# A change to a kernel

A Trainium2 kernel in raw Bass. Each change is traced through the code before it is run; then its result is given, and at the end why.

## The inputs

From the reference program:

~~~python
D_MODEL = 1024
BATCH = 1
SEQ = 512
DEPTH = 2
DEC_BATCH = 8
DEC_SEQ = 16
PAST_LEN = 512
CHUNK = 64
MIX_WIDTH = D_MODEL
RET_HEADS = 4
RET_HEAD_DIM = 64
RET_WIDTH = RET_HEADS * RET_HEAD_DIM
FOX_HEADS = 8
FOX_HEAD_DIM = 64
FOX_WIDTH = FOX_HEADS * FOX_HEAD_DIM
CONV_DIM = MIX_WIDTH - RET_WIDTH - FOX_WIDTH
CONV_W = 3
FFN_CONV_W = 3
D_FF = 256 * ((8 * D_MODEL // 3 + 255) // 256)
FOX_QBLOCK = 128
ROPE_BASE = 10000.0
NORM_EPS = 1e-6
PROJ_SIZES = (RET_WIDTH,) * 4 + (FOX_WIDTH,) * 3 + (FOX_HEADS,) + (CONV_DIM,) * 3
PROJ_DIM = sum(PROJ_SIZES)
kernel_name = "hybrid_streaming_retention_fox_conv"
_drawn_inputs = setup_inputs
def setup_inputs(seed: int = 0) -> dict:
    key = jax.random.key(seed)
    ks = jax.random.split(key, 24)
    f32 = jnp.float32
    nrm = lambda k, shape, sc: jax.random.normal(k, shape, f32) * sc
    return {
        "x_prompt": nrm(ks[0], (BATCH, SEQ, D_MODEL), 1.0),
        "x_sample": nrm(ks[1], (DEC_BATCH, DEC_SEQ, D_MODEL), 1.0),
        "cache_fox_k": nrm(ks[2], (DEPTH, DEC_BATCH, PAST_LEN, FOX_HEADS, FOX_HEAD_DIM), 1.0),
        "cache_fox_v": nrm(ks[3], (DEPTH, DEC_BATCH, PAST_LEN, FOX_HEADS, FOX_HEAD_DIM), 1.0),
        "cache_fox_logf": jax.nn.log_sigmoid(jax.random.uniform(ks[4], (DEPTH, DEC_BATCH, PAST_LEN, FOX_HEADS), f32, 1.0, 6.0)),
        "state_ret": nrm(ks[5], (DEPTH, DEC_BATCH, RET_HEADS, RET_HEAD_DIM, RET_HEAD_DIM), 0.3),
        "state_conv": nrm(ks[6], (DEPTH, DEC_BATCH, CONV_W - 1, CONV_DIM), 1.0),
        "state_ffn_conv": nrm(ks[7], (DEPTH, DEC_BATCH, FFN_CONV_W - 1, D_FF), 1.0),
        "norm_mix": 1.0 + nrm(ks[8], (DEPTH, D_MODEL), 0.02),
        "w_in": nrm(ks[9], (DEPTH, D_MODEL, PROJ_DIM), D_MODEL ** -0.5),
        "ret_gn_gain": 1.0 + nrm(ks[10], (DEPTH, RET_WIDTH), 0.02),
        "fox_q_gain": 1.0 + nrm(ks[11], (DEPTH, FOX_HEADS, FOX_HEAD_DIM), 0.02),
        "fox_k_gain": 1.0 + nrm(ks[12], (DEPTH, FOX_HEADS, FOX_HEAD_DIM), 0.02),
        "fox_f_bias": jax.random.uniform(ks[13], (DEPTH, FOX_HEADS), f32, 1.0, 6.0),
        "conv_w": nrm(ks[14], (DEPTH, CONV_W, CONV_DIM), CONV_W ** -0.5),
        "w_out": nrm(ks[15], (DEPTH, MIX_WIDTH, D_MODEL), MIX_WIDTH ** -0.5),
        "norm_ffn": 1.0 + nrm(ks[16], (DEPTH, D_MODEL), 0.02),
        "w_gate": nrm(ks[17], (DEPTH, D_MODEL, D_FF), D_MODEL ** -0.5),
        "w_up": nrm(ks[18], (DEPTH, D_MODEL, D_FF), D_MODEL ** -0.5),
        "ffn_conv_w": nrm(ks[19], (DEPTH, FFN_CONV_W, D_FF), FFN_CONV_W ** -0.5),
        "w_down": nrm(ks[20], (DEPTH, D_FF, D_MODEL), D_FF ** -0.5),
    }
def setup_inputs(seed=0):
    import zlib
    import numpy as np
    out = dict(_drawn_inputs(seed))
    spreads = {}
    factors = {'ret_gn_gain': 6.532, 'fox_q_gain': 8.0, 'fox_k_gain': 2.873}
    for name, (base, spread) in spreads.items():
        noise = np.random.default_rng([zlib.crc32(name.encode()), seed]).standard_normal(out[name].shape)
        drawn = base * np.exp(spread * noise) if base else spread * noise
        out[name] = __import__('jax').numpy.asarray(drawn.astype(out[name].dtype))
    for name, factor in factors.items():
        out[name] = (out[name] * factor).astype(out[name].dtype)
    return out
~~~

## The kernel

This version passes the check below. Parts that the changes do not touch are left out, as marked.

~~~python
from contextlib import ExitStack
import numpy as np
import concourse.bass as bass
from concourse import mybir
F32 = mybir.dt.float32
F32R = mybir.dt.float32r
BF16 = mybir.dt.bfloat16
ACT = mybir.ActivationFunctionType
ALU = mybir.AluOpType
X = mybir.AxisListType.X
P = 128
D = 1024
KT = D // P
SEQ, NB, NS, PAST = 512, 8, 16, 512
NTOK = SEQ + NB * NS
TT = NTOK // P
# ... lines 17 to 21 left out
DFF = 2816
PAIRS = DFF // 256
# ... lines 24 to 27 left out
HALF = NTOK // 2
# ... lines 29 to 31 left out
NLAST = 2 + NB * 2
NCT = 2 + DFF // P
NEG = -1e30
SLOTS = 3
FL, CC, CH, CB, WO, G0 = 4, 22, 24, 26, 28, 36
C0 = 2
SLABS = G0 + 4 + 6 * (PAIRS - 1) + 2
LOOP0 = G0 + 4
DLAST = SLABS - 2
EV = 16
EV_LAST = LOOP0 + EV * (PAIRS - 1)
# ... lines 43 to 89 left out
class Banks:
# ... lines 91 to 101 left out
        for _, bank in jobs:
            per[bank] += 1
        self.per = per
        for key, bank in jobs:
# ... lines 106 to 110 left out
        bank, before, per = self.jobs[key]
        v = l * self.n[bank] + (before + 1)
        return v if per is None else v + it * per[bank]
    def bank(self, key):
        return self.jobs[key][0]
    def wait_room(self, eng, key, l, it=None):
        eng.wait_ge(self.free[self.bank(key)], self.count(key, l, it))
    def wait_full_before(self, eng, key, l, it=None):
        eng.wait_ge(self.full[self.bank(key)], self.count(key, l, it) - 1)
    def wait_full(self, eng, key, l, it=None):
        eng.wait_ge(self.full[self.bank(key)], self.count(key, l, it))
    def wait_taken(self, eng, key, l, it=None):
        eng.wait_ge(self.free[self.bank(key)], self.count(key, l, it) + 1)
    def wait_all_taken(self, eng, keys, l):
        last = {self.bank(key): key for key in sorted(keys, key=lambda key: self.jobs[key][1])}
        for key in last.values():
# ... lines 127 to 141 left out
    o = 0
    for qb in qbs:
        yield qb, o, P * (qb + 1)
        o += P * (qb + 1)
def fox_stat(n, i, par):
    hp, j = divmod(n, 3)
# ... lines 148 to 153 stand in the diff
        ("c2", "S4", "B22"), ("a4", "A22", "T4"))
WINO_BANKS = {"g": {"a": 0, "b": 1, "c": 2}, "u": {"a": 3, "b": 2, "c": 1}}
WINO_OUT = {"a1": (0, 0), "b1": (0, 0), "c1": (1, 1), "a3": (1, 1), "a2": (0, 1), "c2": (0, 1), "a4": (1, 0)}
WINO_SUMS = (("S1", 1), ("S2", 2), ("S3", 4), ("S4", 5))
RING = (2, 3, 4, 5, 6, 7, 8, 0, 1)
def wino_event(kind, i):
# ... lines 160 to 171 left out
    if 1 <= n <= NB:
        jobs += [(("pt", n - 1), 6), (("so", n - 1), 5)]
    if n >= 1:
        jobs.append((("po", n), 7))
    return jobs
# ... lines 177 to 183 stand in the diff
        for g in range(2):
            j(("hT", 0, t, g), (2 * t + g) % 3)
    cb = chunk_banks()
    def chunk(c):
        for t in range(TT):
# ... lines 189 to 199 left out
    for n, (hp, jb) in enumerate(ret_units()):
# ... lines 201 to 224 left out
    for n, (hp, qbs) in enumerate(fox_units()):
# ... lines 226 to 229 left out
    for n, (hp, qbs) in enumerate(fox_units()):
# ... lines 231 to 239 left out
    for t in range(TT):
        for g in range(2):
            j(("hT", 1, t, g), 4 + (2 * t + g) % 4)
    for i in range(4):
        j(("g", "pro", i // 2, i % 2), i)
    for i in range(4):
# ... lines 246 to 252 stand in the diff
    return [(0, HALF, 0)] if half == 0 else [(0, SEQ - HALF, HALF), (SEQ - HALF, HALF, None)]
def build(nc, a):
    with ExitStack() as ctx:
        sems = {}
        def sem(name):
            sems[name] = ctx.enter_context(nc.semaphore(name))
            return sems[name]
        bank = [ctx.enter_context(nc.psum_tensor(f"bank{i}", [P, 512], F32)) for i in range(8)]
        B = Banks([sem(f"full{i}") for i in range(8)], [sem(f"free{i}") for i in range(8)])
# ... lines 262 to 292 left out
        hhi = own("hhi", [P, KT, NTOK], F32R)
        hlo = own("hlo", [P, KT, NTOK], F32R)
        taps = own("taps", [P, NCT, NTAP])
        last = own("last", [P, NCT, NLAST])
# ... lines 297 to 309 left out
        (fqg, fkg, gng, t2f, qbd) = region(
            [("fqg", [P, FW], F32), ("fkg", [P, FW], F32), ("gng", [P, RW], F32)],
            [("t2f", [P, 4, HALF], F32)],
# ... lines 313 to 317 left out
        (fqT, fkT, fv, h11, h12, guhi, gulo, gact, t2h, t2l, s1, s2) = region(
            [("fqT", [P, 4, NTOK], F32), ("fkT", [P, 4, NTOK], F32), ("fv", [P, TT, FW], F32)],
            [("h11", [P, 4, HALF], F32), ("h12", [P, 4, HALF], F32)],
            [("guhi", [P, 2, NTOK], F32R), ("gulo", [P, 2, NTOK], F32R), ("gact", [P, 2, NY], F32),
             ("t2h", [P, 4, HALF], F32R), ("t2l", [P, 4, HALF], F32R), ("s1", [P, 512], F32), ("s2", [P, 512], F32)])
        (gs, t4h) = region([("gs", [P, TT, RW], F32)], [("t4h", [P, 4, HALF], F32R)])
        (rT, kw, rv, decp, decs, s0, kb, kT, vb, _, pTf, _, ycv, rows, gpad, gu, _, lrows, t4l, s3, s4, _, _, _, h21, h22,
         _, _, _, xhi, xlo) = region(
# ... lines 326 to 331 left out
            [("gpad", [P, 2, PADDED], F32), ("gu", [P, 2, NTOK], F32), ("gap", [P, 512], F32),
             ("lrows", [NLAST, CW + DFF], F32), ("t4l", [P, 4, HALF], F32R), ("s3", [P, 512], F32), ("s4", [P, 512], F32)],
            [("by_gpad", [P, 2, PADDED], F32), ("by_gu", [P, 2, NTOK], F32), ("by_gap", [P, 512], F32),
             ("h21", [P, 4, HALF], F32), ("h22", [P, 4, HALF], F32)],
            [("by_gpad2", [P, 2, PADDED], F32), ("by_gu2", [P, 2, NTOK], F32), ("by_gap2", [P, 512], F32),
             ("xhi", [P, 3, 512], F32R), ("xlo", [P, 3, 512], F32R)])
        (upad, ccs, t3h, t3l, kbo, flr, vm, gnd, gnsq, _, roT, lc, lcd, lexp, nct) = region(
            [("upad", [P, 2, PADDED], F32), ("ccs", [P, 2, NTOK], F32)],
            [("t3h", [P, 4, HALF], F32R), ("t3l", [P, 4, HALF], F32R)],
# ... lines 341 to 347 left out
        (xn, t1h, t1l, tA, n2, n1, ptr, rso, qw, pf, ps, pTs, ob) = region(
            [("xn", [P, 2, D], F32)],
            [("t1h", [P, 4, HALF], F32R), ("t1l", [P, 4, HALF], F32R)],
# ... lines 351 to 358 left out
        t_full = {"T1": h11, "T2": t2f, "T3": h12, "T4": h21}
        t_hi_lo = {"B11": (hhi[:, 0:4, 0:HALF], hlo[:, 0:4, 0:HALF]), "B21": (hhi[:, 4:8, 0:HALF], hlo[:, 4:8, 0:HALF]),
                   "B22": (hhi[:, 4:8, HALF:], hlo[:, 4:8, HALF:]), "T1": (t1h, t1l), "T2": (t2h, t2l),
                   "T3": (t3h, t3l), "T4": (t4h, t4l)}
        def part(hi, s):
            main, extra = (whi, xhi) if hi else (wlo, xlo)
# ... lines 365 to 403 left out
        h_hi = sem("h_hi")
# ... lines 405 to 426 left out
        fss = sem("fss")
        frs = sem("frs")
        fn_ready = sem("fn_ready")
        k_stored = [sem(f"k_stored{i}") for i in range(2)]
        stores = sem("stores")
# ... lines 432 to 437 stand in the diff
        q_ready = sem("q_ready")
        smax = sem("smax")
        u_last = sem("u_last")
        gpad_hist = sem("gpad_hist")
        gconv = sem("gconv")
        gsilu = sem("gsilu")
        gu_hi = sem("gu_hi")
        gu_ready = sem("gu_ready")
        glast = sem("glast")
        t_sum = sem("t_sum")
        t_hi = sem("t_hi")
# ... lines 449 to 454 stand in the diff
        def mark(first, n, key):
            for s_ in range(first, first + n - 1):
                used_index[s_] = len(used_index)
            final[first + n - 1] = key
        mark(0, 4, ("c", 0, TT - 1))
# ... lines 460 to 466 left out
        mark(G0, 2, ("g", "pro", 1, 1))
        mark(G0 + 2, 2, ("u", "pro", 1, 1))
# ... lines 469 to 485 left out
        LOADS = [UNTIL_LOOP[s] + PER_TURN[s] * (PAIRS - 1) + (s > 0) for s in range(SLOTS)]
# ... lines 487 to 489 left out
        def wait_loaded_loop(eng, j, l, it):
            if j == 5:
                eng.wait_ge(up1_in, it * 16 + 16 * (l * (PAIRS - 1) + 1))
# ... lines 493 to 495 left out
        def nth(n, l, more=1):
            return l * EVENTS + (n if n < DLAST else EV_LAST + n - DLAST) + more
# ... lines 498 to 501 left out
        def nth_sum(kind, i, l, it):
            return it * 8 + (l * 8 * (PAIRS - 1) + (0 if kind == "g" else 4) + i + 1)
# ... lines 504 to 507 left out
        def forget_part(n, lo_):
            k = 4 * (n - FL)
            return wfl[:, k:k + 4, lo_, :]
# ... lines 511 to 520 left out
        def _(sp):
# ... lines 522 to 533 left out
            def slab_src(n, l):
# ... lines 535 to 543 left out
                if n < G0:
                    c, i = divmod(n - WO, 4)
                    return w_tile(a["w_out"], l, 2 * i, 2, 512 * c, 512)
                w, i = (a["w_gate"], n - G0) if n < G0 + 2 else (a["w_up"], n - G0 - 2)
# ... lines 548 to 551 left out
            def down_src(l, it, c):
                v = a["w_down"][bass.ds(l, 1), bass.ds(it * 256, 256) if it is not None else
                                slice((PAIRS - 1) * 256, DFF), :]
# ... lines 555 to 574 left out
            for l in range(DEPTH):
# ... lines 576 to 660 left out
                def ffn_loads(it, further):
                    for j, e in ((3, 4), (4, 6)):
                        load(LOOP0 + j, l, ffn_src(j, it), (e, it))
                    for j, e in ((2, 7), (0, 8), (1, 13)) if further else ():
                        load(LOOP0 + j, l, ffn_src(j, it + 1), (e, it))
                    if further:
# ... lines 667 to 677 left out
                with sp.Fori(0, PAIRS - 2) as it:
                    ffn_loads(it, True)
                ffn_loads(PAIRS - 2, False)
                for c, e in ((0, 8), (1, 13)):
                    load(DLAST + c, l, down_src(l, None, c), (e, PAIRS - 2))
                if l + 1 < DEPTH:
                    B.wait_full(sp, ("g", "loop", "a4"), l, PAIRS - 2)
                    apart(sp)
                    wait_lo(sp, 15, l, PAIRS - 2)
                    apart(sp)
                    first_loads(l + 1, l + 1)
                for g in range(2, 6):
                    B.wait_taken(sp, ("last", g), l)
                    apart(sp)
                sp.wait_ge(gu_ready, l * PAIRS + PAIRS)
                apart(sp)
                for k_, (p_, s_), c0, c1 in ((0, ("p_conv", "s_conv"), 0, CW), (1, ("p_ffn", "s_ffn"), CW, CW + DFF)):
                    sp.dma_start(a[p_][bass.ds(l, 1)].rearrange("o b w c -> (o b w) c"), lrows[0:2, c0:c1]).then_inc(stores, 16)
                    sp.dma_start(a[s_][bass.ds(l, 1)].rearrange("o b w c -> (o b w) c"), lrows[2:18, c0:c1]).then_inc(stores, 16)
# ... lines 697 to 710 left out
        def _(pool):
# ... lines 712 to 724 left out
            def norm(which, l):
                for t in range(TT):
                    pool.wait_ge(sumsq, l * (2 * TT) + which * TT + t + 1)
                    apart(pool)
                    rsqrt(SS + t, VAR + t, RS + t, 1, 1.0 / D, rstd)
            for l in range(DEPTH):
                norm(0, l)
# ... lines 732 to 773 left out
                for ft in range(2):
                    pool.tensor_copy(last[:, ft, 0:2], upad[:, ft, SEQ:SEQ + 2])
                    pool.tensor_copy(last[:, ft, 2:18].rearrange("p (b w) -> p b w", b=NB),
# ... lines 777 to 798 left out
                norm(1, l)
# ... lines 800 to 809 left out
                def ffn_last(c):
                    for f in range(2):
                        lp = last[:, bass.ds(c + f, 1), :] if not isinstance(c, int) else last[:, c + f:c + f + 1, :]
# ... lines 813 to 833 left out
                pool.wait_ge(gconv, l * (2 * PAIRS) + 2)
                apart(pool)
                ffn_last(2)
                def ffn_side(it, further):
                    ffn_pads(it * 2 + 4)
                    weight_sums("u", it, it)
                    pool.wait_ge(gconv, it * 2 + (l * (2 * PAIRS) + 4))
                    apart(pool)
                    ffn_last(it * 2 + 4)
                    if further:
                        weight_sums("g", it + 1, it)
                with pool.Fori(0, PAIRS - 2) as it:
                    ffn_side(it, True)
                ffn_side(PAIRS - 2, False)
        @block.scalar
        def _(act):
            split_to = [0]
            def split(n, l):
                wait_loaded(act, n, l)
                if n in (FL, FL + 1):
                    act.activation(forget_part(n, 0), forget_raw(n), ACT.Copy).then_inc(hi_split, 1)
                    return
                act.activation(whi[:, slot(n), 0:width(n)], raw[:, slot(n), 0:width(n)], ACT.Copy).then_inc(hi_split, 1)
            def upto(n, l):
                while split_to[0] <= n:
                    if split_to[0] >= SLOTS or l == 0:
                        wait_used(act, split_to[0] - SLOTS, l)
                    elif split_to[0] == 0:
                        B.wait_full(act, ("u", "loop", "a4"), l - 1, PAIRS - 2)
                    else:
                        B.wait_full(act, ("d", "end", split_to[0] - 1, TT - 1), l - 1)
                    split(split_to[0], l)
                    split_to[0] += 1
            def part_hi(kind, i, l, it):
# ... lines 868 to 874 left out
                act.activation(by_k(part(True, wino_block(kind, i))), src, ACT.Copy).then_inc(hi_split, 1)
# ... lines 876 to 887 left out
            def down_hi(c, l, it):
                wait_loaded_loop(act, 2 + c, l, it)
                act.activation(whi[:, c, :], raw[:, slot(LOOP0 + 2 + c), :], ACT.Copy).then_inc(hi_split, 1)
            def norm(which, l, splits):
                def rounded(t):
                    for g in range(2):
                        B.wait_full(act, ("hT", which, t, g), l)
# ... lines 895 to 900 stand in the diff
                        upto(1, l)
                    if t < TT:
                        act.wait_ge(x_in[t], 16)
                        act.wait_ge(x_done, l * (2 * TT) + (which * TT + TT + t + 1))
                        if t >= 2:
                            B.wait_full(act, ("hT", which, t - 2, 1), l)
                        act.activation(xn[:, t % 2, :], x[:, t, :], ACT.Square, accum_out=col(SS + t)).then_inc(sumsq, 1)
                    if t > 1 or t == 1 and (l > 0 or which > 0):
# ... lines 909 to 914 stand in the diff
                split_to[0] = 0
                def evac(key, out, l, it=None, view=None):
                    B.wait_full(act, key, l, it)
                    src = bank[B.bank(key)][:, :] if view is None else view(bank[B.bank(key)])
                    act.activation(out, src, ACT.Copy).then_inc(B.free[B.bank(key)], 1)
                def quad(b):
                    return b[:, :].rearrange("p (c n) -> p c n", c=4)
                norm(0, l, {0: 0, 1: 2} if l == 0 else {0: 0, 2: 1, 3: 2})
# ... lines 923 to 927 left out
                for half in range(2):
                    evac(("fl", half), flr[:, half * HALF:(half + 1) * HALF], l, view=lambda b: b[0:2 * FH, 0:HALF])
                upto(C0 + 6, l)
                def silu_tile(t):
# ... lines 932 to 934 left out
                    act.activation(rv[:, t, :], bk[:, 0:256], ACT.Copy).then_inc(B.free[B.bank(("c", 1, t))], 1)
                def turned(name, dst, n, l):
                    for t in range(TT):
                        if name == "rt" and t == TT - 1:
                            for t_ in range(2):
                                silu_tile(t_)
# ... lines 941 to 978 left out
                act.activation(ncp[0:104, :], bank[B.bank("cs")][0:104, :], ACT.Copy, scale=-1.0).then_inc(nct_ready, 1)
                B.wait_full(act, "cc", l)
                bk = bank[B.bank("cc")]
                act.activation(ncc[0:64, :], bk[0:64, :], ACT.Copy, scale=-1.0)
                act.activation(nct[64:128, :], bk[64:128, :], ACT.Copy, scale=-1.0).then_inc(nct_ready, 1)
                act.wait_ge(wcn_ready, l + 1)
                act.activation(ncn[0:64, :], wcn[0:64, :], ACT.Copy)
                act.activation(wcnh[64:128, :], wcn[64:128, :], ACT.Copy).then_inc(nct_ready, 1)
                upto(k_ + 4, l)
                act.wait_ge(nc_ready, l + 1)
                for i in range(4):
                    ft, half = i // 2, i % 2
                    evac(("cc_", ft, half), ccs[:, ft, half * HALF:(half + 1) * HALF], l, view=lambda b: b[:, 0:HALF])
# ... lines 992 to 994 left out
                def tokens_hi(g):
                    w_ = 256 if g < 2 else P
                    B.wait_full(act, ("orT", g), l)
                    act.activation(hhi[:, 0:2, 256 * g:256 * g + w_],
                                   bank[B.bank(("orT", g))][:, :].rearrange("p (r c) -> p r c", r=2)[:, :, 0:w_],
                                   ACT.Copy).then_inc(cat_hi, 1)
                for n in range(NU + 3):
# ... lines 1002 to 1014 left out
                    if n < NU:
                        hp, qbs = units[n]
                        act.wait_ge(nmax, l * NU + n + 1)
                        for par in range(2):
                            key = ("fs", n, par)
                            for i, (qb, o, N) in enumerate(fox_offsets(qbs)):
# ... lines 1021 to 1024 left out
                        if n == 5:
                            B.wait_taken(act, ("cb_", 1, 1), l)
                            act.activation(hhi[:, 6:8, :], oc[:, :, :], ACT.Copy).then_inc(cat_hi, 1)
# ... lines 1028 to 1031 left out
                    if n >= 3 and n % 3 == 2:
                        key = ("fo", n // 3 - 1)
                        B.wait_full(act, key, l)
                        act.activation(hhi[:, 1 + n // 3, 0:SEQ], bank[B.bank(key)][:, :], ACT.Copy).then_inc(cat_hi, 1)
                def step(n):
# ... lines 1037 to 1041 left out
                    if n < NB:
                        act.wait_ge(smax, l * NB + n + 1)
                        o = SB + 8 * (n % 2)
                        for key, c0, n_, acc in ((("ss", n), 0, 512, 3), (("sn", n), 512, P, 4)):
                            act.activation(ps[:, n % 2, c0:c0 + n_], bank[B.bank(key)][:, 0:n_], ACT.Exp, bias=col(o + 2),
                                           accum_out=col(o + acc)).then_inc(B.free[B.bank(key)], 1)
                for n in range(STEPS):
                    step(n)
# ... lines 1050 to 1056 stand in the diff
                        B.wait_full(act, key, l)
                        for c0, c1, t0 in token_pieces(half):
                            src = bank[B.bank(key)][:, c0:c1]
                            if t0 is None:
                                ins = act.activation(gpad[:, ft, 2 + SEQ:].rearrange("p (b s) -> p b s", b=NB)[:, :, 2:],
                                                     src.rearrange("p (b s) -> p b s", b=NB), ACT.Copy)
                            else:
                                ins = act.activation(gpad[:, ft, 2 + t0:2 + t0 + c1 - c0], src, ACT.Copy)
# ... lines 1065 to 1069 left out
                def t_high(i):
                    name = f"T{i}"
                    act.wait_ge(t_sum, l * 4 + i)
                    act.activation(t_hi_lo[name][0][:, :, :], t_full[name][:, :, :], ACT.Copy).then_inc(t_hi, 1)
                def first_tap(ft, nth_):
                    act.wait_ge(gpad_hist, nth_ + (l * PAIRS + 1))
                    act.activation(gact[:, ft, 0:NY], gpad[:, ft, 0:NY], ACT.Copy,
# ... lines 1077 to 1080 left out
                upto(G0 + 3, l)
# ... lines 1082 to 1088 left out
                for i in range(4):
                    if i == 2:
                        wait_used(act, G0 + 2, l)
                    part_hi("g", i, l, 0)
                silu(l * (2 * PAIRS))
# ... lines 1094 to 1098 left out
                def copied(kind, name, it):
# ... lines 1100 to 1102 left out
                    for c0, c1, t0 in token_pieces(half):
                        src = bank[B.bank(key)][:, c0:c1]
                        if t0 is None:
                            out = (gpad[:, ft, 2 + SEQ:].rearrange("p (b s) -> p b s", b=NB)[:, :, 2:] if kind == "g"
                                   else gu[:, ft, SEQ:].rearrange("p (b s) -> p b s", b=NB))
                            ins = act.activation(out, src.rearrange("p (b s) -> p b s", b=NB), ACT.Copy)
                        else:
                            out = gpad[:, ft, 2 + t0:2 + t0 + c1 - c0] if kind == "g" else gu[:, ft, t0:t0 + c1 - c0]
                            ins = act.activation(out, src, ACT.Copy)
                    ins.then_inc(B.free[B.bank(key)], 1)
                def pair(it, further):
                    act.wait_ge(glast, it + (l * PAIRS + 1))
                    copied("g", "a1", it)
                    act.wait_ge(gu_done, it + (l * PAIRS + 1))
                    act.activation(guhi[:, :, :], gu[:, :, :], ACT.Copy).then_inc(gu_hi, 1)
# ... lines 1118 to 1129 left out
                    silu(it * 2 + (l * (2 * PAIRS) + 2), [0])
                    up_hi(5, l, it)
                    silu(it * 2 + (l * (2 * PAIRS) + 2), [1])
                    up_hi(6, l, it)
                    if further:
# ... lines 1135 to 1145 left out
                    else:
                        copied("u", "a1", it)
                        copied("u", "c1", it)
                        B.wait_full(act, ("u", "loop", "a2"), l, it)
                        split(DLAST, l)
                        copied("u", "a2", it)
                        B.wait_full(act, ("u", "loop", "a3"), l, it)
                        split(DLAST + 1, l)
# ... lines 1154 to 1161 stand in the diff
                                   ACT.Copy).then_inc(B.free[B.bank(("last", g))], 1)
        @block.vector
        def _(dve):
            split_to = [0]
            def split(n, l):
                dve.wait_ge(hi_split, nth(n, l))
                if n in (FL, FL + 1):
                    dve.tensor_tensor(forget_part(n, 1), forget_raw(n), forget_part(n, 0).bitcast(F32),
                                      ALU.subtract).then_inc(lo_split, 1)
                    return
                s_, w_ = slot(n), width(n)
                dve.tensor_tensor(wlo[:, s_, 0:w_], raw[:, s_, 0:w_], whi[:, s_, 0:w_].bitcast(F32),
                                  ALU.subtract).then_inc(lo_split, 1)
            def upto(n, l):
                while split_to[0] <= n:
                    split(split_to[0], l)
# ... lines 1178 to 1189 left out
            def lo(out, full_, hi):
                return dve.tensor_tensor(out, full_, hi.bitcast(F32), ALU.subtract)
            def norm(which, l, splits, before=lambda t: None):
                def remainder(t):
                    for g in range(2):
                        key = ("hT", which, t, g)
                        dve.wait_ge(h_hi, l * (4 * TT) + which * (2 * TT) + 2 * t + g + 1)
                        lo(hlo[:, 4 * g:4 * g + 4, t * P:(t + 1) * P],
                           bank[B.bank(key)][:, :].rearrange("p (k n) -> p k n", k=4),
                           hhi[:, 4 * g:4 * g + 4, t * P:(t + 1) * P]).then_inc(B.free[B.bank(key)], 1)
                for t in range(TT + 1):
                    before(t)
                    if l == 0 and which == 0 and t == 1:
                        remainder(0)
                        upto(1, l)
                    if t < TT:
                        if t == 0:
                            dve.wait_ge(gains_in, l * 32 + 16 * (which + 1))
                        dve.wait_ge(rstd, l * (2 * TT) + which * TT + t + 1)
                        dve.scalar_tensor_tensor(out=xn[:, t % 2, :], in0=x[:, t, :], scalar=col(RS + t), in1=gains[:, :],
                                                 op0=ALU.mult, op1=ALU.mult).then_inc(xn_ready, 1)
                    if t > 1 or t == 1 and (l > 0 or which > 0):
                        remainder(t - 1)
                    if t in splits:
                        upto(splits[t], l)
            def heads(ap, n=FH):
                return ap.rearrange("p (h d) -> p h d", h=n)
            def add_last(t, l):
                for c in range(2):
                    key = ("d", "end", c, t)
# ... lines 1220 to 1232 left out
            for l in range(DEPTH):
                split_to[0] = 0
                def complete_last(t):
                    for t_ in (0, 1) if t == 0 else range(t + 1, min(t + 2, TT)):
                        add_last(t_, l - 1)
                if l == 0:
                    norm(0, l, {0: 0, 1: 2})
                else:
                    norm(0, l, {0: 0, 2: 1, 3: 2}, complete_last)
# ... lines 1242 to 1286 left out
                for n, (hp, jb) in enumerate(ret_units()):
# ... lines 1288 to 1428 left out
                lo(ncn[64:128, :], wcn[64:128, :], wcnh[64:128, :]).then_inc(nc_ready, 1)
# ... lines 1430 to 1432 left out
                def mul_bank(out_of, key, other):
                    ft, half = key[-2:]
                    for c0, c1, t0 in token_pieces(half):
                        src = bank[B.bank(key)][:, c0:c1]
                        t1 = None if t0 is None else t0 + c1 - c0
# ... lines 1438 to 1469 left out
                def fox_max(n):
                    for par in range(2):
                        B.wait_full(dve, ("fs", n, par), l)
                        for i, (qb, o, N) in enumerate(fox_offsets(units[n][1])):
# ... lines 1474 to 1476 left out
                def fox_scale(m):
# ... lines 1478 to 1483 left out
                    for par in range(2):
                        for i, (qb, o, N) in enumerate(fox_offsets(qbs)):
# ... lines 1486 to 1492 left out
                def heads_lo(hp):
                    key = ("fo", hp)
                    dve.wait_ge(cat_hi, l * HIS + (2 + hp if hp < 3 else 8))
                    lo(hlo[:, 2 + hp, 0:SEQ], bank[B.bank(key)][:, :],
                       hhi[:, 2 + hp, 0:SEQ]).then_inc(B.free[B.bank(key)], 1)
                def tokens_lo(g):
# ... lines 1499 to 1501 left out
                    lo(hlo[:, 0:2, 256 * g:256 * g + w_], bank[B.bank(key)][:, :].rearrange("p (r c) -> p r c", r=2)[:, :, 0:w_],
                       hhi[:, 0:2, 256 * g:256 * g + w_]).then_inc(B.free[B.bank(key)], 1)
# ... lines 1504 to 1514 left out
                for n in range(2, NU + 3):
# ... lines 1516 to 1521 left out
                    if n == 6:
                        dve.wait_ge(cat_hi, l * HIS + 1)
                        lo(hlo[:, 6:8, :], oc[:, :, :], hhi[:, 6:8, :]).then_inc(cat_lo, 1)
# ... lines 1525 to 1574 left out
                lo(hlo[:, 2:6, SEQ:], os_[:, :, :], hhi[:, 2:6, SEQ:]).then_inc(cat_lo, 1)
# ... lines 1576 to 1581 left out
                    add(("wo", 0, t), 0, t)
                    if t == 1:
                        upto(WO + 6, l)
                upto(WO + 7, l)
                def complete(t):
                    for t_ in (0, 1) if t == 0 else range(t + 1, min(t + 2, TT)):
# ... lines 1588 to 1594 stand in the diff
                    hi, lo_ = t_hi_lo[f"T{i}"]
                    lo(lo_[:, :, :], t_full[f"T{i}"][:, :, :], hi[:, :, :]).then_inc(t_lo, 1)
                def other_taps(ft, nth_):
                    dve.wait_ge(tap_first, nth_ * 2 + (l * 2 * PAIRS + ft + 1))
                    for j in (1, 2):
                        ins = dve.scalar_tensor_tensor(out=gact[:, ft, :], in0=gpad[:, ft, j:j + NY], scalar=ftap[:, ft, j:j + 1],
                                                       in1=gact[:, ft, :], op0=ALU.mult, op1=ALU.add)
# ... lines 1602 to 1633 stand in the diff
                    part_lo("g", i, l, 0)
                dve.drain()
                dve.wait_ge(gsilu, l * (2 * PAIRS) + 2)
                for i in range(4):
                    key = ("u", "pro", i // 2, i % 2)
                    B.wait_full(dve, key, l)
                    mul_bank(plain(gu), key, conv_out(gact)).then_inc(B.free[B.bank(key)], 1)
                dve.drain().then_inc(gu_done, 1)
                down_lo(0, l, 0)
                def added(kind, name, it):
                    key = (kind, "loop", name)
                    ft, half = WINO_OUT[name]
                    out_of = in_padded(gpad) if kind == "g" else plain(gu)
                    B.wait_full(dve, key, l, it)
                    for c0, c1, t0 in token_pieces(half):
                        src = bank[B.bank(key)][:, c0:c1]
                        t1 = None if t0 is None else t0 + c1 - c0
                        out = out_of(ft, t0, t1)
# ... lines 1652 to 1658 stand in the diff
                    B.wait_taken(dve, ("g", "loop", "a1"), l, it)
                    added("g", "b1", it)
                    part_lo("u", 1, l, it)
                    B.wait_taken(dve, ("g", "loop", "c1"), l, it)
                    added("g", "a3", it)
                    part_lo("u", 2, l, it)
# ... lines 1665 to 1667 left out
                    other_taps(0, it + 1)
# ... lines 1669 to 1674 left out
                    other_taps(1, it + 1)
# ... lines 1676 to 1680 left out
                        down_add(n)
                    dve.drain()
                    def gate_lo(i):
                        if further:
                            part_lo("g", i, l, it + 1)
                    for i in range(3):
# ... lines 1687 to 1692 stand in the diff
                    gate_lo(4)
                    B.wait_taken(dve, ("u", "loop", "a2"), l, it)
                    added("u", "c2", it)
                    gate_lo(5)
                    dve.drain()
                    dve.wait_ge(gsilu, it * 2 + (l * (2 * PAIRS) + 4))
                    for out_of, in_of, ft, t0, t1 in ((plain(gu), conv_out(gact), 0, 0, SEQ),
                                                      (plain(gu), conv_out(gact), 1, HALF, SEQ),
# ... lines 1701 to 1706 stand in the diff
                    dve.tensor_tensor(gu[:, 1, 0:HALF], bank[B.bank(key)][:, 0:HALF], gact[:, 1, 0:HALF],
                                      ALU.mult).then_inc(B.free[B.bank(key)], 1)
# ... lines 1709 to 1722 stand in the diff
        @block.tensor
        def _(pe):
            ident = K("ident")
            identb = maskb[:, 0:P]
            def mm(out, lhsT, rhs, start, stop):
# ... lines 1728 to 1736 left out
            def wait_h(which, l, t):
                for g in range(2):
                    B.wait_taken(pe, ("hT", which, t, g), l)
            def tm_slab(n, i, last_, acts, nk, kbase, keys, l, tiles=range(TT)):
                ready(n, l)
                s_ = slot(n)
                hi, lo_ = acts
                for t in tiles:
# ... lines 1745 to 1747 left out
                    for k in range(nk):
                        ts = slice(t * P, t * P + P)
                        ins = mm3(out, hi[:, kbase + k, ts], lo_[:, kbase + k, ts], whi[:, s_, 512 * k:512 * k + 512],
# ... lines 1751 to 1755 left out
            def fm_job(n0, keys, l, parts=(0, 1)):
                for i in parts:
                    ready(n0 + i, l)
                    s_ = slot(n0 + i)
                    for key in keys:
                        ft, half = key[-2:]
                        out = bank[B.bank(key)][:, 0:HALF]
                        if i == 0:
                            B.wait_room(pe, key, l)
                        for k in range(4):
                            ws = slice(256 * k + P * ft, 256 * k + P * ft + P)
                            ts = slice(half * HALF, half * HALF + HALF)
                            ins = mm3(out, whi[:, s_, ws], wlo[:, s_, ws], hhi[:, 4 * i + k, ts], hlo[:, 4 * i + k, ts],
# ... lines 1769 to 1775 left out
                if parts[0][1].shape[0] < P:
                    apart(pe)
                for dst, src in parts:
                    ins = pe.transpose(dst, src, ident[0:src.shape[0], 0:src.shape[0]])
                fill(ins, key)
# ... lines 1781 to 1786 stand in the diff
                        transposes(key, [(bk[:, k * P:k * P + P], xn[:, t % 2, (4 * g + k) * P:(4 * g + k + 1) * P])
                                         for k in range(4)], l)
                    after(t)
            def turn(name, src, t, l):
                key = (name, t)
                bk = bank[B.bank(key)]
                transposes(key, [(bk[:, k * P:k * P + P], src[:, k * P:k * P + P]) for k in range(4)], l)
            def down_end(t, l):
                for c in range(2):
                    tm_slab(DLAST + c, 0, True, (guhi, gulo), 2, 0, [("d", "end", c, t_) for t_ in range(TT)], l, tiles=[t])
            def chunk0(i, l, tiles=range(TT)):
                tm_slab(i, i, i == 3, (hhi, hlo), 2, 2 * i, [("c", 0, t) for t in range(TT)], l, tiles=tiles)
            def chunk(c, l, name, ready_):
                for i, t0, t1, t in CHUNK_PARTS:
                    tm_slab(C0 + 4 * c + i, i, i == 3, (hhi, hlo), 2, 2 * i, [("c", c, t_) for t_ in range(TT)], l,
# ... lines 1802 to 1808 left out
            for l in range(DEPTH):
                def first_slabs(t):
                    if l > 0 and t < 2:
                        down_end(3 + t, l - 1)
                    for t_ in ((0,) if l == 0 else ()) if t == 0 else () if t == 1 else (0, 1) if l > 0 and t == 2 else (t - 1,):
                        wait_h(0, l, t_)
                        for i in range(2):
                            chunk0(i, l, [t_])
                norm(0, l, first_slabs)
# ... lines 1818 to 1825 left out
                for half in range(2):
                    key = ("fl", half)
                    B.wait_room(pe, key, l)
                    ts = slice(half * HALF, half * HALF + HALF)
                    for k in range(KT):
                        for h_ in (hhi, hlo):
                            ins = mm(bank[B.bank(key)][0:2 * FH, 0:HALF], wfl[:, k, :, :].rearrange("p s n -> p (s n)"),
                                     h_[:, k, ts], k == 0 and h_ is hhi, k == KT - 1 and h_ is hlo)
# ... lines 1834 to 1840 left out
                def chunk2(i, tiles, l):
                    tm_slab(C0 + 8 + i, i, i == 3, (hhi, hlo), 2, 2 * i, [("c", 2, t) for t in range(TT)], l, tiles=tiles)
# ... lines 1843 to 1926 left out
                for hp in range(2):
                    for b in range(NB):
                        c0 = hp * P + b * NS
                        for par in range(2):
                            r0 = 64 * par
                            ins = mm(out[r0:r0 + 64, c0:c0 + NS], s0[r0:r0 + 64, hp, b * HD:(b + 1) * HD],
# ... lines 1933 to 1979 left out
                for n in range(NU + 3):
                    if n < NU:
# ... lines 1982 to 1985 left out
                        for i, (qb, o, N) in enumerate(fox_offsets(qbs)):
# ... lines 1987 to 2007 left out
                    if 2 <= n < NU + 2:
# ... lines 2009 to 2011 left out
                        for i in range(nb):
# ... lines 2013 to 2015 left out
                            transposes(key, [(bk[:, j * P:(j + 1) * P], pf[:, m % 3, par, k * P:(k + 1) * P])
                                             for j, (par, k) in enumerate(blocks)], l)
# ... lines 2018 to 2087 left out
                def out_slab(n, l, tiles=range(TT)):
                    c, i = divmod(n, 4)
                    tm_slab(WO + n, i, i == 3, (hhi, hlo), 2, 2 * i, [("wo", c, t) for t in range(TT)], l, tiles=tiles)
# ... lines 2091 to 2107 left out
                def gate_part(i, half):
                    fm_job(G0, [("g", "pro", ft, half) for ft in range(2)], l, parts=(i,))
                def first_half(t):
                    if t < 2:
                        out_end(3 + t)
                    if t == TP - 1:
                        for t_ in range(TP - 1):
                            wait_h(1, l, t_)
                    if t >= TP - 1:
                        gate_part(t - (TP - 1), 0)
                norm(1, l, first_half)
                for t in (TP - 1, TS):
# ... lines 2120 to 2125 stand in the diff
                        key = (kind, "loop", name)
                        if tokens in t_full:
                            pe.wait_ge(t_lo, l * 4 + int(tokens[1]))
                        wait_lo(pe, wino_event(kind, i), l, it)
                        B.wait_room(pe, key, l, it)
                        out = bank[B.bank(key)][:, 0:HALF]
                        s_ = wino_block(kind, i)
                        hi, lo_ = t_hi_lo[tokens]
                        for k in range(4):
                            ws = slice(P * k, P * k + P)
                            ins = mm3(out, part(True, s_)[:, ws], part(False, s_)[:, ws], hi[:, k, :], lo_[:, k, :],
                                      k == 0 and name[1] == "1", k == 3)
                        fill(ins, key)
                def down(it):
                    pe.wait_ge(gu_ready, it + (l * PAIRS + 1))
                    for c in range(2):
                        wait_lo(pe, 7 + c, l, it)
                        for t in range(TT):
# ... lines 2144 to 2146 left out
                            for k in range(2):
                                s_ = (RING[7 + k] if c == 0 else RING[k])
                                ins = mm3(bank[B.bank(key)][:, :], guhi[:, k, ts], gulo[:, k, ts], part(True, s_),
                                          part(False, s_), k == 0, k == 1)
                            fill(ins, key)
                with pe.Fori(0, PAIRS - 1) as it:
# ... lines 2153 to 2155 left out
                pe.wait_ge(glast, l * PAIRS + PAIRS)
                for g in range(6):
                    bk = bank[B.bank(("last", g))]
                    transposes(("last", g), [(bk[0:NLAST, k * P:(k + 1) * P], last[:, 4 * g + k, :]) for k in range(4)], l)
                pe.wait_ge(gu_ready, l * PAIRS + PAIRS)
# ... lines 2161 to 2177 left out
    arrays.update(c_tables=c_tables, c_decay=c_decay, c_masks=c_masks.astype(ml_dtypes.bfloat16))
# ... lines 2179 to 2186 left out
~~~

## The check

Each version is built for the chip and then run in the instruction-level simulator with its race detector on. The run must end, and the outputs must be finite and agree with the reference within bounds. A version can fail by a data race, a semaphore race, a deadlock, NaN or inf, wrong values, a read of memory that it has not written, or a refusal by the build. The simulator fills memory that was never written with NaN and refuses most reads of bytes that still belong to an earlier tile. The race detector takes semaphore waits and drains, with what follows from them, as order. Queue order serves between TensorE's matmuls and transposes, except in the row-tile case below; on another engine it does not order a compute instruction's write after an earlier compute instruction's read, whatever the distance. It also counts as data races, when nothing orders them, two engines on one PSUM bank and 32-partition quadrant, reads included; two matmuls from different row tiles of one tiling mode into one bank and quadrant; and two Pool instructions in which different Q7 cores both read or both write the same 16 partitions, the cores being counted from each operand's start partition. A wait on an engine's compute instruction covers its earlier compute instructions. Most reads of SBUF or PSUM bytes last written under another tensor's name are refused, padding included.

## Change 1, to the kernel above

~~~diff
--- before.py
+++ after.py
@@ -148,6 +148,8 @@
     return 8 * hp + 2 * ((0, 1, 3)[j] + i) + par
 def fox_banks_t(qbs):
     return 1 if qbs == (1,) else 2
+LAST_BANKS = (0, 1, 2, 4, 5, 6)
+END_BANKS = (3, 7, 0, 1, 2, 4, 5, 6, 3, 7)
 D_BANKS = (4, 5, 6, 7, 4, 5, 6, 7, 4, 5)
 U_BANKS = (6, 7, 4, 5)
 WINO = (("a1", "A11", "B11"), ("c1", "S1", "T1"), ("a2", "S2", "T2"), ("b1", "A12", "B21"), ("a3", "S3", "T3"),
@@ -177,7 +179,7 @@
 def down_jobs():
     return [(("d", "loop", nc, t), D_BANKS[5 * nc + t]) for nc in range(2) for t in range(TT)]
 def end_jobs():
-    return [(("d", "end", nc, t), 3 + (2 * t + nc) % 5) for t in range(TT) for nc in range(2)]
+    return [(("d", "end", nc, t), END_BANKS[2 * t + nc]) for t in range(TT) for nc in range(2)]
 def plan_banks(banks):
     j = banks.job
     for t in range(TT):
@@ -246,7 +248,7 @@
         j(("u", "pro", i // 2, i % 2), U_BANKS[i])
     banks.loop(PAIRS - 1, wino_jobs("g") + down_jobs() + wino_jobs("u"))
     for g in range(6):
-        j(("last", g), g % 4)
+        j(("last", g), LAST_BANKS[g])
     for key, b in end_jobs():
         j(key, b)
 def token_pieces(half):
@@ -432,6 +434,7 @@
         hist_u = sem("hist_u")
         u_ready = sem("u_ready")
         cat_hi = sem("cat_hi")
+        h_full = sem("h_full")
         cat_lo = sem("cat_lo")
         nmax = sem("nmax")
         pnorm = sem("pnorm")
@@ -449,6 +452,8 @@
         t_lo = sem("t_lo")
         s_sum = sem("s_sum")
         gu_done = sem("gu_done")
+        gu_first = sem("gu_first")
+        gu_hi_end = sem("gu_hi_end")
         tap_first = sem("tap_first")
         used_index = {}
         final = {}
@@ -895,6 +900,14 @@
                         act.activation(hhi[:, 4 * g:4 * g + 4, t * P:(t + 1) * P],
                                        bank[B.bank(("hT", which, t, g))][:, :].rearrange("p (k n) -> p k n", k=4),
                                        ACT.Copy).then_inc(h_hi, 1)
+                def second_half(t):
+                    c0 = max(HALF - t * P, 0)
+                    for g, out in enumerate((h12, h22)):
+                        B.wait_taken(act, ("hT", which, t, g), l)
+                        ins = act.activation(out[:, :, t * P + c0 - HALF:(t + 1) * P - HALF],
+                                             bank[B.bank(("hT", which, t, g))][:, :].rearrange("p (k n) -> p k n", k=4)[:, :, c0:],
+                                             ACT.Copy)
+                    ins.then_inc(h_full, 1)
                 for t in range(TT + 1):
                     if l == 0 and which == 0 and t == 1:
                         rounded(0)
@@ -909,6 +922,9 @@
                         rounded(t - 1)
                     if t in splits:
                         upto(splits[t], l)
+                    if which == 1 and t >= TT - 1:
+                        for t_ in (2, 3) if t < TT else (4,):
+                            second_half(t_)
             act.wait_ge(pool_const, 1)
             act.activation(xn[:, 1, 0:1], mhalf[:, 0:1], ACT.Square)
             for l in range(DEPTH):
@@ -1050,7 +1066,7 @@
                 B.wait_taken(act, ("po", STEPS - 1), l)
                 act.activation(hhi[:, 2:6, SEQ:], os_[:, :, :], ACT.Copy).then_inc(cat_hi, 1)
                 upto(G0 - 1, l)
-                norm(1, l, {0: G0, 2: G0 + 1, 3: G0 + 2})
+                norm(1, l, {0: G0, 3: G0 + 1, 4: G0 + 2})
                 def gate(*parts):
                     for ft, half in parts:
                         key = ("g", "pro", ft, half)
@@ -1154,8 +1170,10 @@
                 with act.Fori(0, PAIRS - 2) as it:
                     pair(it, True)
                 pair(PAIRS - 2, False)
+                act.wait_ge(gu_first, l + 1)
+                act.activation(guhi[:, 0, :], gu[:, 0, :], ACT.Copy).then_inc(gu_hi_end, 1)
                 act.wait_ge(gu_done, l * PAIRS + PAIRS)
-                act.activation(guhi[:, :, :], gu[:, :, :], ACT.Copy).then_inc(gu_hi, 1)
+                act.activation(guhi[:, 1, :], gu[:, 1, :], ACT.Copy).then_inc(gu_hi_end, 1)
                 for g in range(6):
                     B.wait_full(act, ("last", g), l)
                     act.activation(lrows[:, g * 512:(g + 1) * 512], bank[B.bank(("last", g))][0:NLAST, :],
@@ -1588,7 +1606,7 @@
                         add(("wo", 1, t_), 1, t_)
                         dve.drain().then_inc(x_done, 1)
                 def whole(out, b):
-                    hi, lo_ = t_hi_lo[b] if b != "B12" else (hhi[:, 0:4, HALF:], hlo[:, 0:4, HALF:])
+                    hi, lo_ = t_hi_lo[b]
                     return dve.tensor_tensor(out[:, :, :], hi.bitcast(F32), lo_.bitcast(F32), ALU.add)
                 def t_low(i):
                     dve.wait_ge(t_hi, l * 4 + i)
@@ -1602,32 +1620,27 @@
                         if j == 1:
                             dve.drain()
                     ins.then_inc(gconv, 1)
-                def completed(t):
-                    complete(t)
-                    if t == TT:
-                        dve.drain()
-                        whole(h11, "B11")
-                        whole(h21, "B21")
-                norm(1, l, {0: G0, 2: G0 + 1, 3: G0 + 2}, completed)
+                norm(1, l, {0: G0, 3: G0 + 1, 4: G0 + 2}, complete)
                 dve.drain()
-                whole(h12, "B12")
+                whole(h11, "B11")
+                whole(h21, "B21")
+                dve.wait_ge(h_full, l * 3 + 3)
                 dve.drain()
                 dve.tensor_tensor(h11[:, :, :], h12[:, :, :], h11[:, :, :], ALU.subtract).then_inc(t_sum, 1)
-                whole(h22, "B22")
                 dve.drain()
                 dve.tensor_tensor(t2f[:, :, :], h22[:, :, :], h11[:, :, :], ALU.subtract).then_inc(t_sum, 1)
                 upto(G0 + 3, l)
                 dve.tensor_tensor(h12[:, :, :], h22[:, :, :], h12[:, :, :], ALU.subtract).then_inc(t_sum, 1)
                 dve.drain()
                 dve.tensor_tensor(h21[:, :, :], h21[:, :, :], t2f[:, :, :], ALU.subtract).then_inc(t_sum, 1)
-                for ft in range(2):
-                    other_taps(ft, 0)
                 t_low(1)
                 for i in range(2):
                     part_lo("g", i, l, 0)
                 t_low(2)
                 for i in range(2, 4):
                     part_lo("g", i, l, 0)
+                for ft in range(2):
+                    other_taps(ft, 0)
                 t_low(3)
                 t_low(4)
                 for i in range(4, 7):
@@ -1652,7 +1665,7 @@
                         ins = dve.tensor_tensor(out, out, by_batch(src) if t0 is None else src, ALU.add)
                     ins.then_inc(B.free[B.bank(key)], 1)
                 def pair(it, further):
-                    dve.wait_ge(gu_hi, it + (l * PAIRS + 1))
+                    dve.wait_ge(gu_hi, it + (l * (PAIRS - 1) + 1))
                     lo(gulo[:, :, :], gu[:, :, :], guhi[:, :, :]).then_inc(gu_ready, 1)
                     down_lo(1, l, it)
                     part_lo("u", 0, l, it)
@@ -1687,6 +1700,8 @@
                         gate_lo(i)
                     B.wait_taken(dve, ("u", "loop", "a1"), l, it)
                     added("u", "b1", it)
+                    if not further:
+                        split(DLAST, l)
                     gate_lo(3)
                     B.wait_taken(dve, ("u", "loop", "c1"), l, it)
                     added("u", "a3", it)
@@ -1701,6 +1716,8 @@
                                                       (plain(gu), conv_out(gact), 0, None, None),
                                                       (plain(gu), conv_out(gact), 1, None, None)):
                         dve.tensor_tensor(out_of(ft, t0, t1), out_of(ft, t0, t1), in_of(ft, t0, t1), ALU.mult)
+                    if not further:
+                        dve.drain().then_inc(gu_first, 1)
                     gate_lo(6)
                     key = ("u", "loop", "a4")
                     B.wait_full(dve, key, l, it)
@@ -1709,14 +1726,14 @@
                     dve.drain().then_inc(gu_done, 1)
                     if further:
                         down_lo(0, l, it + 1)
-                    else:
-                        split(DLAST, l)
-                        split(DLAST + 1, l)
                 with dve.Fori(0, PAIRS - 2) as it:
                     pair(it, True)
                 pair(PAIRS - 2, False)
-                dve.wait_ge(gu_hi, l * PAIRS + PAIRS)
-                lo(gulo[:, :, :], gu[:, :, :], guhi[:, :, :]).then_inc(gu_ready, 1)
+                for ft in range(2):
+                    dve.wait_ge(gu_hi_end, l * 2 + ft + 1)
+                    ins = lo(gulo[:, ft, :], gu[:, ft, :], guhi[:, ft, :])
+                ins.then_inc(gu_ready, 1)
+                split(DLAST + 1, l)
                 if l + 1 == DEPTH:
                     for t in range(TT):
                         add_last(t, l)
@@ -1781,6 +1798,8 @@
             def norm(which, l, after):
                 for t in range(TT):
                     pe.wait_ge(xn_ready, l * (2 * TT) + which * TT + t + 1)
+                    if which == 1 and t == 4:
+                        pe.wait_ge(h_full, l * 3 + 1)
                     for g in range(2):
                         key = ("hT", which, t, g)
                         bk = bank[B.bank(key)]
@@ -2120,6 +2139,7 @@
                     wait_h(1, l, t)
                 for i in range(2):
                     gate_part(i, 1)
+                pe.wait_ge(h_full, l * 3 + 3)
                 fm_job(G0 + 2, [("u", "pro", i // 2, i % 2) for i in range(4)], l)
                 def products(kind, it):
                     for i, (name, _, tokens) in enumerate(WINO):
~~~

### Trace

1. The hunks in order.
   - Bank tables: `LAST_BANKS` and `END_BANKS` replace the modulo rules for the `last` and `("d","end")` jobs.
   - New semaphores: `h_full`, `gu_first`, `gu_hi_end`.
   - ACT norm: `second_half(t)` copies PSUM `hT` banks into `h12`, `h22`. Splits of G0+1 and G0+2 move one trip later, on ACT and DVE.
   - ACT tail: `guhi` is written in two halves under `gu_hi_end`.
   - DVE: `whole` loses B12 and `h22`, waits on `h_full`. `other_taps(ft, 0)` moves behind `part_lo("g", 3)`.
   - DVE tail: the `gu_hi` base changes; `split(DLAST)` moves up, `split(DLAST + 1)` moves down; `gulo` is written by halves.
   - PE: two `h_full` waits.

2. Coverage of `h12` and `h22`. HALF is 320. For t=2, c0=64, columns 0:64; for t=3, c0=0, columns 64:192; for t=4, columns 192:320. The loop over g gives k 0:4 to `h12` and 4:8 to `h22`. All 320 columns are written under their own names before `dve.wait_ge(h_full, l * 3 + 3)`. An ACT copy from PSUM to fp32 SBUF is legal. No hole remains.

3. Are the `hT` banks held long enough? Banks are 4+(2t+g)%4: t=2 in 4,5; t=3 in 6,7; t=4 in 4,5. `remainder` releases the bank by its free count, so PE could refill bank 4 for t=4 while ACT still reads t=2. PE's `h_full >= l*3+1` at t=4 stops that: the first increment is on the g=1 copy of t=2, and covers the g=0 copy. The next jobs in 4..7 are `("u","pro")` on 6,7,4,5, after `h_full >= l*3+3`. The `g` prologue uses 0..3. ACT reads after `wait_taken`, so DVE has left the bank. The Trainium skill's PSUM page counts even read against read as a collision; none occurs here.

4. Can the t=4 wait hang? ACT at its t=4 needs `x_done`, hT(2) full, hT(3) full, then `upto(G0 + 2)` needing slab G0-1 used. PE uses that slab before t=4 (`out_end(3 + t)` for t<2). `second_half(2)` needs DVE `remainder(2)`, in DVE trip 3. `second_half(3)` needs `remainder(3)`, in DVE trip 4, after the multiply that needs ACT's Square of tile 4; ACT issues that Square first. DVE's `upto(G0 + 2)` waits for an ACT split issued before `second_half`. `gate_part` for G0+1 comes after the trip-3 splits if TP is 4. PE then has `h_full` 1. At trip 5, `rounded(4)`, `remainder(4)`, `second_half(4)` follow. No cycle.

5. What did the bytes of `h12` and `h22` hold? `h12` shares its start with `fqT` and, in the loop, `gulo`. `h22` shares with attention buffers, `lrows` and `xhi`. ACT's write follows `x_done` of tile 4, which is behind the output projection on PE and a DVE drain. Pool's work is covered through hT(3), `xn_ready` and `rstd`. Any wait DVE made before that `x_done` carries over too. The rest of the region list is left out. `xhi` comes later, in the Winograd parts.

6. DVE sums. `h11`, `h21` are formed from `hhi`/`hlo` after a drain; then the `h_full` wait and a drain. `h11 = h12 - h11`, drain, `t2f = h22 - h11`, then `h12 = h22 - h12`, drain, `h21 = h21 - t2f`. Each in-place write follows a drain after its earlier reader. Values match the former hi+lo sums up to rounding.

7. Does moving `other_taps` deadlock with ACT? DVE now needs t_hi 1 and 2 and `g` parts 0..3 before it raises `gconv`. ACT issues `part_hi("g", 0..3)` before `silu(l * (2 * PAIRS))`; the `wait_used(act, G0 + 2, l)` inside needs PE's `u` prologue, whose slabs DVE has already split by `upto(G0 + 3)`. The `t_high(1)` and `t_high(2)` calls lie in left-out lines; the printed lines show no cycle. `part_lo` overwrites blocks whose hi writes already waited for use.

8. Counts at the tail. `gu_hi` now rises PAIRS-1=10 times a layer; DVE waits `it + l*10 + 1`. For l=1, it=0 that is 11: right. `gu_ready` rises 10+1=11 per layer, as PE waits. `gu_hi_end` rises 2 per layer, waited at 2l+1, 2l+2. `gu_first` rises once.

9. Is `guhi[:, 0, :]` written too early? At `gu_first` all of ft 0 is multiplied and drained; only `gu[:, 1, 0:HALF]` is pending. PE's last `down` reads `guhi`, but DVE had by then waited for `("u","loop","c2")`, which PE issues after `down`; matmuls complete in program order by the Trainium skill's TensorE page. DVE's earlier reads of `guhi` precede the drain. The write is ordered, and `gulo[:, 0]` likewise.

10. `split(DLAST)` moved. DVE waits `hi_split` after `added("u","b1")`. ACT raises it after u a1, c1 copied and a2 full; PE's a2 precedes b1. So no cycle. The lo order stays: `gate_lo` does nothing on the last turn. Event total: 40 + 8 + 16·9 + 8 = 200 = EV_LAST, agreeing with the constants if the remaining `u` parts lie in the left-out lines above. ACT's a2 wait covers the slot's readers. `split(DLAST + 1)` stays next in sequence, before PE's second slab.

11. Banks at the end. `last` takes 0,1,2,4,5,6, all freed in the final turn; end tiles take (3,7),(0,1),(2,4),(5,6),(3,7). SP's waits for g 2..5 cover ACT's earlier g 0,1. In layer 1, PE issues hT(0) on 0,1 and hT(1) on 2,0, interleaved with `down_end(3)` on 5,6 and `down_end(4)` on 3,7: disjoint. Banks 0,1 are released by `add_last(1)`, bank 2 by `add_last(2)`, each before the matching `xn_ready`. Bank 3's second use needs `add_last(0)`, DVE's first. Counts follow issue order per bank.

12. Weighing: no fault emerges. The riskiest new access is `second_half` reading a bank already marked free; PE's `h_full` waits at t=4 and before `fm_job(G0 + 2, ...)` close it. What stays uncertain is the left-out ACT order around `t_high`. The forecast is a pass.

Verdict before the run: it passes the check (chance of passing: 82 in 100).

### Result

The version passed the check. It also gave the right result on a Trainium2 chip.

## Why change 1 passed

A near version failed with a data race:

~~~text
PsumBankConflict: PSUM bank conflict (core 0): Activation READ(bank4) and the earlier DVE READ(bank4) both use PSUM bank 4, partitions 0-31, and nothing orders them: the earlier instruction is DVE instruction #378 and engine Activation is only synchronized with DVE instructions through #377.
Prior Instruction I-3971 : DVE TensorTensor wait:S[h_hi]>=15 out=[dt.float32r@hlo_56_set+256:[[5120, 128], [640, 4], [1, 128]]] in=[dt.float32@bank4_set:[[512, 128], [1, 512]], dt.float32@hhi_55_set+256:[[5120, 128], [640, 4], [1, 128]]] op=AluOpType.subtract  update:S[free4]++1
[cut]
~~~

From that version to this one:

~~~diff
--- before.py
+++ after.py
@@ -904,4 +904,5 @@
                     c0 = max(HALF - t * P, 0)
                     for g, out in enumerate((h12, h22)):
+                        B.wait_taken(act, ("hT", which, t, g), l)
                         ins = act.activation(out[:, :, t * P + c0 - HALF:(t + 1) * P - HALF],
                                              bank[B.bank(("hT", which, t, g))][:, :].rearrange("p (k n) -> p k n", k=4)[:, :, c0:],
@@ -920,9 +921,9 @@
                     if t > 1 or t == 1 and (l > 0 or which > 0):
                         rounded(t - 1)
+                    if t in splits:
+                        upto(splits[t], l)
                     if which == 1 and t >= TT - 1:
                         for t_ in (2, 3) if t < TT else (4,):
                             second_half(t_)
-                    if t in splits:
-                        upto(splits[t], l)
             act.wait_ge(pool_const, 1)
             act.activation(xn[:, 1, 0:1], mhalf[:, 0:1], ACT.Square)
~~~

The easiest place to break is `second_half`. ACT reads the `hT` banks a second time, into `h12` and `h22`, while DVE's `remainder` reads those same banks. For t=2, g=0 the bank is 4+(2·2+0)%4 = 4.

The line that keeps it right is `B.wait_taken(act, ("hT", which, t, g), l)`. It waits for the count that DVE's subtract adds to `free`, so DVE has left the bank before ACT starts.

The near version lacked that line; it also ran `upto(splits[t], l)` after `second_half`, which the message does not name. Its message names this pair: an ACT read of bank 4 against `DVE TensorTensor wait:S[h_hi]>=15`. The value fits: 10+4+0+1 = 15, with output at `hlo`+256 (t=2) and `update:S[free4]++1`. ACT was synchronized only through DVE #377, and the read is #378.

The rule, that two engines may not be unordered on one PSUM bank and quadrant even if both read, is in the check and the message. The Trainium skill's PSUM page also measures ScalarE-read with VectorE-read as a collision.

The other side is the refill. Once DVE has freed the bank, PE could write tile 4 into banks 4 and 5 under ACT's read. `pe.wait_ge(h_full, l * 3 + 1)` at t=4 prevents that, and the wait for `l * 3 + 3` guards the `u` prologue. What happens without those two waits is not run.

The trace in hindsight. The forecast was right, and step 3 decided it: it found both the order against DVE ("ACT reads after `wait_taken`") and the order against PE through `h_full`. Step 12 names only the PE side as the closing line; the near run shows that the DVE side also needs its own.

Step 5 is false at "`h12` shares its start with `fqT`". In the region list `h11` comes first with 4·320 = 1280 floats, so `h11` has that start and `h12` likely begins 1280 floats into `fqT`, whose size is 2560.

Step 4 rested on "if TP is 4" and step 7 on left-out `t_high` calls. Step 5 left most of the region list untraced. The pass settles these doubts for the simulator, and the correct chip result agrees.

To carry over. When a change gives a PSUM bank a second reader on another engine, check that this reader waits for the first reader's release, and that the next writer of the bank waits for the new reader as well as for the old free count.
